# A change to a kernel

A Trainium2 kernel in raw Bass. Each change is traced through the code before it is run; then its result is given, and at the end why.

## The inputs

From the reference program:

~~~python
D_MODEL = 2048
BATCH = 1
SEQ = 256
DEPTH = 1
CHUNK = 64
HEAD_DIM = 64
D_MIX = D_MODEL
A_WIDTH = D_MIX // 4
B_WIDTH = D_MIX // 4
C_WIDTH = D_MIX // 4
D_WIDTH = D_MIX - A_WIDTH - B_WIDTH - C_WIDTH
A_HEADS = A_WIDTH // HEAD_DIM
B_HEADS = B_WIDTH // HEAD_DIM
C_HEADS = C_WIDTH // (2 * HEAD_DIM)
A_DECAY_LORA = 64
A_ICLR_LORA = 64
A_GATE_LORA = 128
B_LEFT_CHUNKS = 8
B_BAND = (B_LEFT_CHUNKS + 1) * CHUNK
REL_CLIP = 128
T5_BUCKETS = 32
T5_MAX_DIST = 128
Q_BLOCK = 128
CONV_WIDTH = 3
N_GROUPS = 4
EXPERTS_PER_GROUP = 8
N_EXPERTS = N_GROUPS * EXPERTS_PER_GROUP
TOP_K_IN_GROUP = 2
EXPERT_HIDDEN = 256
RMS_EPS = 1e-6
RWKV_GN_EPS = 64e-5
SUBLN_EPS = 1e-5
NEG_INF = -1e30
A_COLS = 3 * A_WIDTH + A_DECAY_LORA + A_ICLR_LORA + A_GATE_LORA
B_COLS = 3 * B_WIDTH
C_COLS = 3 * C_WIDTH
D_COLS = 3 * D_WIDTH
IN_COLS = A_COLS + B_COLS + C_COLS + D_COLS
kernel_name = "hybrid_parallel_heads_streaming_encoder"
~~~

The reference program's inputs, by name, type and shape:

~~~text
x: float32 [1, 256, 2048]
w_in: float32 [1, 2048, 6400]
w_out: float32 [1, 2048, 2048]
norm_mix: float32 [1, 2048]
norm_ffn: float32 [1, 2048]
norm_final: float32 [2048]
rwkv_mu: float32 [1, 1792]
rwkv_w0: float32 [1, 512]
rwkv_w2: float32 [1, 64, 512]
rwkv_a0: float32 [1, 512]
rwkv_a2: float32 [1, 64, 512]
rwkv_g2: float32 [1, 128, 512]
rwkv_k_k: float32 [1, 512]
rwkv_k_a: float32 [1, 512]
rwkv_r_k: float32 [1, 8, 64]
rwkv_gn_w: float32 [1, 512]
rwkv_gn_b: float32 [1, 512]
band_rel_bias: float32 [1, 8, 257]
t5_rel_bias: float32 [32, 4]
diff_lambda_q1: float32 [1, 64]
diff_lambda_k1: float32 [1, 64]
diff_lambda_q2: float32 [1, 64]
diff_lambda_k2: float32 [1, 64]
diff_subln_w: float32 [1, 128]
conv_w: float32 [1, 3, 512]
router_group_w: float32 [1, 2048, 4]
router_group_b: float32 [1, 4]
router_expert_w: float32 [1, 2048, 32]
router_expert_b: float32 [1, 32]
expert_w_gate: float32 [1, 32, 2048, 256]
expert_w_up: float32 [1, 32, 2048, 256]
expert_w_down: float32 [1, 32, 256, 2048]
~~~

## The kernel

This version passes the check below. Parts that the changes do not touch are left out, as marked.

~~~python
from contextlib import ExitStack
import math
import numpy as np
import concourse.bass as bass
from concourse import mybir
P = 128
SEQ, DM = 256, 2048
NM = SEQ // P
KT = DM // P
CH = 64
HD = 64
AW = DM // 4
# ... lines 13 to 43 left out
def constants():
    i, j = np.arange(P)[:, None], np.arange(P)[None, :]
    ident = np.eye(P)
# ... lines 47 to 57 left out
    before = i < j
    slot = np.broadcast_to(np.arange(1, CAP + 1), (P, CAP))
    down = np.broadcast_to(np.arange(NEX, 0, -1), (P, NEX))
    parts = [ident, gram.reshape(P, -1), levels_t.reshape(P, -1), lev0, ident64, headones, before, slot, down]
    return np.concatenate([np.asarray(a, np.float32) for a in parts], 1)
def build(nc, A, out):
# ... lines 64 to 66 left out
    with ctx:
        def sb(name, shape, dt=f32):
            return ctx.enter_context(nc.sbuf_tensor(name, shape, dt))
        def sem(name):
            return ctx.enter_context(nc.semaphore(name))
# ... lines 72 to 91 left out
        xs, xsq, gain1, diag = at(112, NM, DM), at(128, NM, DM), at(144, KT), at(144.25, NM, P)
# ... lines 93 to 123 left out
        yg2, sq_dump, x2n, gain3 = at_r("yg2", 160, 2, 2, 512), at(144, 512), at(112, NM, DM), at(176, DM)
# ... lines 125 to 135 left out
        ident = cut(P)
# ... lines 137 to 140 left out
        headones, before, slot_ix = cut(P), cut(P), cut(CAP)
        down8 = cut(NEX)
        mu, omu = sb("mu", [P, 14]), sb("omu", [P, 14])
# ... lines 144 to 154 left out
        ones = sb("ones", [P, P])
# ... lines 156 to 159 left out
        st = sb("st", [P, 64])
# ... lines 161 to 172 left out
        e_dif = sb("e_dif", [P, NM, NGR + NEX])
        rt = sb("rt", [P, NM, 16])
        keys = sb("keys", [P, NM, (ROUNDS * NGR + 1) * NPAIR])
        ovf = sb("ovf", [P, NP16 + 1])
        ovi = sb("ovi", [P, 1], i32)
        coef = sb("coef", [P, 2, 3])
        Sel = sb("Sel", [P, NM, P])
        gain_tp, gain_pt = at(178.5, KT), sb("gain_pt", [P, KT])
        SelT = sb("SelT", [P, 2, NM, P], f32r)
        ssq = sb("ssq", [P, NM, 4])
        bank = [ctx.enter_context(nc.psum_tensor(f"bank{i}", [P, 512], f32)) for i in range(8)]
        K, PJ = bank[:6], bank[6:]
        def x_bank(b):
            return (K + [PJ[1], K[0]])[b]
        rel_dram = nc.dram_tensor("rel_scratch", [8, 512], f32)
        x2_dram = nc.dram_tensor("x2_scratch", [SEQ, DM], f32)
        t5_dram = nc.dram_tensor("t5_scratch", [4, SPAN], f32)
        x_ld = [sem(f"x_ld{m}") for m in range(NM)]
        gain_ld, par_ld, par2_ld, par3_ld, const_ld = (sem(n) for n in ("gain_ld", "par_ld", "par2_ld", "par3_ld", "const_ld"))
        ring_ld = [[sem(f"ring_ld{s}_{h}") for h in range(2)] for s in range(2)]
        moe_ld = [sem(f"moe_ld{s}") for s in range(NW)]
        later_ld = [sem(f"later_ld{s}") for s in range(NW_LATER)]
# ... lines 195 to 201 stand in the diff
            sq1_done diag0_done diag1_done halves_zero knorm_done prep var_ready rstd_done xt_ready xhi_done xlo_done
            pool_ones tanhA sgA lora_ps lora_ev kkn_ps g_ev scan_ready
            prep_done nat_ps nat_ev gram_ps gram_ev n_ev bon_ps bon_ev ct_done t1_ps t1_ev xu_ps xu_ev
            g_ps gs_ev u_ps us_ev s_ps s_ev y_ps ynat_done yt_ps yhi_done ylo_done kr_done relx_done t5_ps t5_ev
            gnw_done sc_ps sm_done ex_done pn_done pt_ps pt_ev o_ps osq_done yc_done oT_ps dconv0 dconv1
            wo_ev sq_done x2p_done x2o_done tx_ps txa_ev txb_ev lgm_ps rw_scaled gate_half logit_dif exp_done z_done h_half
            rank_ps total_ps keys_done cw_done coef_half route_done low_used high_used sel_done ga_ps ga_ev coef_ps coef_ev th_done h_done
            hT_ps hT_ev yg_hi yg_lo selT_ps selT_ev sct_ps sct_ev dn_low dn_high sq3_done go""".split()
        s = {n: sem(n) for n in names}
        class Steps:
            def __init__(self, eng, own):
                self.eng, self.own, self.count = eng, own, {}
            def __call__(self, ins, signal=None):
                g = signal if signal is not None else self.own
                self.count[g] = self.count.get(g, 0) + 1
                ins.then_inc(g, 1)
                self.eng.wait_ge(g, self.count[g])
        ctx.enter_context(nc.allow_non_contiguous_dma(reason="parameter vectors of a few KiB"))
        block = ctx.enter_context(nc.Block())
        order = [6, 2, 3, 0, 1, 4, 5] + list(range(7, 19)) + [19, 21, 23, 20, 22, 24]
        assert len(order) == NU_IN
        natural = (11, 12, 17, 18)
# ... lines 224 to 240 left out
        w_in_v = A["w_in"].rearrange("l (t p) n -> p (l t) n", p=P)
        w_out_v = A["w_out"].rearrange("l (t p) n -> p (l t) n", p=P)
        wg_v, wu_v = (A[n].rearrange("l (g h a s) (p t) n -> (l g) h s a p (t n)", g=NGR, h=2, a=2, s=2, t=KT)
                      for n in ("expert_w_gate", "expert_w_up"))
        wd_v = A["expert_w_down"].rearrange("l (g h a s) (p k) n -> (l g) h s a p (k n)", g=NGR, h=2, a=2, s=2, p=P)
        x_v = A["x"].rearrange("b (m p) d -> (b m) p d", p=P)
        x_cols = A["x"].rearrange("b (m p) d -> p (b m) d", p=P)
        x2_cols = x2_dram[:, :].rearrange("(m p) d -> p m d", p=P)
        out_v = out.rearrange("b (m p) d -> (b m) p d", p=P)
        def bc(v, n=P):
            return bass.AP(v.tensor, v.offset, [[0, n]] + [list(a) for a in v.ap])
        def cols(v):
            return v.rearrange("l (t p) -> p (l t)", p=P)
# ... lines 254 to 266 left out
        def _(sp):
            for m in range(NM):
                sp.dma_start(xs[:, m, :], x_v[m]).then_inc(x_ld[m], 16)
            def moe_unit(g, k, later=False, half=None):
# ... lines 271 to 277 left out
                sp.dma_start(dst, src).then_inc(ld, 16)
            def store_x2(nb):
                sp.wait_ge(s["wo_ev"], NM * (nb + 1))
                sp.dma_start(x2_cols[:, :, nb * 512:(nb + 1) * 512], x2b[nb % 3]).then_inc(x2_st[nb], 16)
            for n in range(NU_IN + NU_OUT):
                for half in range(2):
                    if n >= 2:
                        sp.wait_ge(s["gran_used"], 4 * (n - 2) + 2 * half + 2)
# ... lines 286 to 294 left out
                    sp.dma_start(dst, src).then_inc(ring_ld[n % 2][half], 16)
                if n == NU_IN:
                    sp.wait_ge(s["sm_done"], sm_count(NBH + NCH - 1))
                    for nb in range(3):
                        sp.dma_start(x2b[nb], x_cols[:, :, nb * 512:(nb + 1) * 512]).then_inc(x2_ld[nb], 16)
                if n in (NU_IN + 4, NU_IN + 6):
                    store_x2((n - NU_IN) // 2 - 2)
                if n == NU_IN + 6:
                    sp.wait_ge(s["tx_ps"], 1)
                    sp.wait_ge(s["x2p_done"], NM)
                    sp.wait_ge(x2_st[0], 16)
                    sp.dma_start(x2b[0], x_cols[:, :, 3 * 512:4 * 512]).then_inc(x2_ld[0], 16)
                if NU_IN + 2 <= n < NU_IN + 7:
                    if n == NU_IN + 3:
                        sp.wait_ge(s["ylo_done"], YD1)
                    moe_unit(0, n - NU_IN - 2)
            sp.wait_ge(s["gran_used"], NG - 6)
            moe_unit(0, 5, half=0)
            sp.wait_ge(s["gran_used"], NG - 4)
# ... lines 314 to 317 left out
            sp.wait_ge(s["gran_used"], NG - 2)
            for k in (6, 7):
                moe_unit(0, k, half=0)
            sp.wait_ge(s["gran_used"], NG)
# ... lines 322 to 324 left out
            for half in range(2):
                for k in range(NW, NW + 4):
                    if half == 0:
                        sp.wait_ge(s["gate_half"], 2 if k < NW + 2 else 4)
                    else:
                        sp.wait_ge(s[used_up(k)], k // 2 + 1)
                    moe_unit(0, k, half=half)
            for g in range(NGR):
                for k in range(NW + 4 if g == 0 else 0, NU_GROUP if g < NGR - 1 else NU_GROUP - 4):
                    sp.wait_ge(s[used_up(k)], (g * NU_GROUP + k) // 2 + 1)
                    moe_unit(g, k)
            for st_ in range(2):
                for part in range(2):
                    for a in range(2):
                        k = NU_GROUP - 4 + 2 * st_ + a
                        sp.wait_ge(s[used_up(k)], ((NGR - 1) * NU_GROUP + k) // 2 + 1)
                        dst, src = (v.rearrange("p (k n) -> p k n", k=2)[:, :, part * 1024:part * 1024 + (512 if st_ + part == 2 else 1024)]
                                    for v in (wslot[((NGR - 1) * NU_GROUP + k) % NW], wd_v[NGR - 1][1][st_][a]))
                        sp.dma_start(dst, src).then_inc(tail_ld[st_][part], 16)
            for a in range(2):
                k = NU_GROUP - 2 + a
                dst, src = (v.rearrange("p (k n) -> p k n", k=2)[:, :, 1536:2048]
                            for v in (wslot[((NGR - 1) * NU_GROUP + k) % NW], wd_v[NGR - 1][1][1][a]))
                sp.dma_start(dst, src).then_inc(ring_ld[0][0], 16)
            sp.wait_ge(s["route_done"], 1)
            more = sp.value_load(ovi[0:1, 0:1], min_val=0, max_val=1)
            with sp.If(more):
                for n in ("low_used", "high_used"):
                    sp.wait_ge(s[n], NGR * NU_GROUP // 2 + CREDIT)
                for nb in range(4):
                    sp.wait_ge(x2_st[nb], 16)
                sp.dma_start(x2o_nat, x2_cols).then_inc(x2o_ld, 16)
                with sp.Fori(1, ROUNDS) as r:
                    with sp.Fori(0, NGR) as j:
                        for k in range(NU_GROUP):
                            sp.wait_ge(s[used_up(k)], (r * NGR + j) * (NU_GROUP // 2) + (k // 2 + 1 + CREDIT - NW_LATER // 2))
                            moe_unit(j, k, True)
            quads = more * (2 * NGR * (ROUNDS - 1)) + 2 * NGR
# ... lines 363 to 383 stand in the diff
                (r_k[:, :], A["rwkv_r_k"].rearrange("l (t e) k -> (e k) (l t)", e=2)),
                (lora[0:64, :], A["rwkv_w2"][0]), (lora[64:128, :], A["rwkv_a2"][0]), (g2[:, :], A["rwkv_g2"][0]),
                (cw[:, :, :], A["conv_w"].rearrange("l j (t p) -> p (l j) t", p=P)),
                (lamv[:, 0, :], bc(A["diff_lambda_q1"][0])), (lamv[:, 1, :], bc(A["diff_lambda_k1"][0])),
                (lamv[:, 2, :], bc(A["diff_lambda_q2"][0])), (lamv[:, 3, :], bc(A["diff_lambda_k2"][0])),
                (subw[:, :], bc(A["diff_subln_w"][0])),
            ]
            def rsqrt(t):
                pool.wait_ge(s["var_ready"], step.count.get(s["rstd_done"], 0) + 1)
                half = mhalf[:, 0:1]
                if len(t.shape) == 3:
                    half = half.unsqueeze(2)
                step(G.tensor_tensor(t, t, half.to_broadcast(list(t.shape)), ALU.pow), s["rstd_done"])
# ... lines 397 to 403 stand in the diff
            pool.dma_start(rb[:, 0:NGR], bc(A["router_group_b"][0])).then_inc(par2_ld, 16)
            pool.dma_start(rb[:, NGR:36], bc(A["router_expert_b"][0])).then_inc(par2_ld, 16)
            pool.wait_ge(s["relx_done"], 3)
            pool.dma_start(rel_dram[:, :], relx[:, :]).then_inc(rel_st, 16)
            pool.wait_ge(s["t5_ev"], 1)
            pool.dma_start(t5_dram[:, :], t5x[:, :]).then_inc(rel_st, 16)
            pool.wait_ge(rel_st, 32)
            for m in range(NM):
                w = P * (m + 1)
                pool.dma_start(biasB[:, :, P * m:P * m + w],
                               bass.AP(rel_dram, P - P * m, [[1, P], [512, 8], [1, w]])).then_inc(bias_ld, 16)
                pool.dma_start(biasC[:, :, P * m:P * m + w],
                               bass.AP(t5_dram, P - P * m, [[1, P], [SPAN, 4], [1, w]])).then_inc(bias_ld, 16)
            pool.wait_ge(s["lora_ps"], 1)
            pool.dma_start(gnw[:, :], bc(A["rwkv_gn_w"][0])).then_inc(par3_ld, 16)
            pool.dma_start(gnb[:, :], bc(A["rwkv_gn_b"][0])).then_inc(par3_ld, 16)
            pool.wait_ge(s["gram_ev"], 8)
            for i in range(10):
                if i >= 2:
                    pool.wait_ge(s["t1_ps"], i - 1)
                step(G.tensor_tensor(CT[:, i % 2], NK[:, i % 2, :, 0, 0, :],
                                     m_levt[:, i // 2 + 1:i // 2 + 2, :].to_broadcast([P, 8, CH]), ALU.mult), s["ct_done"])
            pool.wait_ge(par3_ld, 32)
            pool.wait_ge(s["bon_ev"], 1)
            pool.wait_ge(s["nat_ev"], 6)
            pool.wait_ge(s["g_ev"], 2)
            pool.wait_ge(s["t1_ps"], 10)
            for m in range(NM):
                step(G.tensor_tensor(H2[:, m], nat[:, 2, m, :].rearrange("p (h v) -> p h v", h=8),
                                     bon[:, m, :].unsqueeze(2).to_broadcast([P, 8, HD]), ALU.mult))
                step(G.tensor_tensor(H2[:, m], H2[:, m], gnb[:, :].rearrange("p (h v) -> p h v", h=8), ALU.add))
                step(G.tensor_tensor(H2[:, m], H2[:, m], Gt[:, m], ALU.mult))
                step(G.tensor_tensor(Gt[:, m], Gt[:, m], gnw[:, :].rearrange("p (h v) -> p h v", h=8), ALU.mult),
                     s["gnw_done"])
            for m in range(NM):
                rsqrt(st[:, 24:32])
            for i in range(NCH):
                rsqrt(cst[:, :, 1:2])
            pool.wait_ge(s["pj_evac"], 3 + 19 - NA)
            b_, c_, h_ = (Dq[:, 0, i] for i in range(3))
            step(G.memset(Du[:, :, 0:2], 0.0))
            step(G.tensor_tensor(Du[:, :, 2:SEQ + 2], c_, h_, ALU.mult))
            for i in range(2):
                step(G.tensor_scalar(c_[:, i], Du[:, i, 0:SEQ], cw[:, 0, i:i + 1], None, ALU.mult))
                for w in (1, 2):
                    step(G.tensor_scalar(h_[:, i], Du[:, i, w:SEQ + w], cw[:, w, i:i + 1], None, ALU.mult))
                    step(G.tensor_tensor(c_[:, i], c_[:, i], h_[:, i], ALU.add))
            step(G.tensor_tensor(c_, c_, b_, ALU.mult), s["dconv0"])
            pool.wait_ge(s["ylo_done"], YC)
            pool.dma_start(gain_tp[:, :], cols(A["norm_ffn"])).then_inc(par2_ld, 16)
            pool.dma_start(gain_pt[:, :], A["norm_ffn"].rearrange("l (p t) -> p (l t)", t=KT)).then_inc(par2_ld, 16)
            pool.dma_start(rw[:, :, 0:NGR], A["router_group_w"].rearrange("l (t p) g -> p (l t) g", t=KT)).then_inc(par2_ld, 16)
            pool.dma_start(rw[:, :, NGR:36], A["router_expert_w"].rearrange("l (t p) g -> p (l t) g", t=KT)).then_inc(par2_ld, 16)
            rsqrt(st[:, 0:NM])
# ... lines 458 to 464 stand in the diff
                step(G.tensor_tensor(x2z[:, cols_], x2n[:, 1, cols_], gain3[:, cols_], ALU.mult), s["z_done"])
                if n == 1:
                    rsqrt(st[:, 0:1])
            rsqrt(st[:, 1:2])
        @block.scalar
        def _(act):
            step = Steps(act, act_)
            A_ = nc.scalar.activation
            def copy(dst, src, signal=None, **kw):
                step(A_(dst, src, ACT.Copy, **kw), signal)
            act.dma_start(const[:, 0:P], A["const"][:, 0:P]).then_inc(const_ld, 16)
# ... lines 476 to 484 stand in the diff
            act.wait_ge(gain_ld, 17)
            A_(gain1, PJ[0][:, 0:KT], ACT.Copy).then_inc(gain_ld, 1)
            act.wait_ge(gain_ld, 18)
            def x_high(b):
                act.wait_ge(s["xt_ready"], b + 1)
                for j in range(2):
                    t = 2 * b + j
                    A_(xTr[:, 0, t, :], x_bank(b)[:, j * SEQ:(j + 1) * SEQ], ACT.Copy,
                       scale=gain1[:, t:t + 1]).then_inc(s["xhi_done"], 1)
            B_dst = [backwards2(qB[:, 0:2]), backwards2(qB[:, 2:4]), kB[:, 0:2], kB[:, 2:4],
                     vB[:, :, 0:U], vB[:, :, U:2 * U]]
            C_dst = [backwards2(qC[:, 0:2]), backwards2(qC[:, 2:4]), kC[:, 0:2], kC[:, 2:4],
                     vC[:, :, 0:U], vC[:, :, U:2 * U]]
            D_dst = [Dq[:, i // 3, i % 3] for i in range(6)]
            def evac(n):
                act.wait_ge(s["gran_used"], 4 * n + 4)
                i = (n - NA) % 6
                src = PJ[n % 2][:, :]
                if n < NA + 6:
                    if i == 0:
                        act.wait_ge(rel_st, 32)
                    dst = B_dst[i]
                elif n < NA + 12:
                    dst = C_dst[i]
# ... lines 509 to 512 left out
                if n < NA + 12 and i < 2:
                    copy(dst, src.rearrange("p (a m t) -> p a m t", a=2, m=2), s["pj_evac"], scale=HD ** -0.5)
# ... lines 515 to 517 left out
            def split_hi():
# ... lines 519 to 526 left out
                A_(hi[:, g % NHI, :], ring[:, n % 2, q, :], ACT.Copy).then_inc(s["hi_done"], 1)
            def advance(k):
                for _ in range(k):
# ... lines 530 to 534 left out
            def keep(n):
                act.wait_ge(s["gran_used"], 4 * n + 4)
                if n == 0:
                    act.wait_ge(s["prep"], 1)
                for h in range(2):
                    i = 2 * order[n] + h
                    A_(mA[:, i, :], PJ[n % 2][:, h * SEQ:(h + 1) * SEQ], ACT.Copy,
                       scale=omu[:, i:i + 1]).then_inc(s["mix1"], 1)
# ... lines 543 to 549 left out
            step(A_(mA[0:64, 12, :], mA[0:64, 12, :], ACT.Tanh), s["tanhA"])
            step(A_(mA[:, 13, :], mA[:, 13, :], ACT.Tanh, scale=0.5), s["tanhA"])
# ... lines 552 to 558 left out
            act.wait_ge(s["prep"], 7)
            for c in range(AT):
                step(A_(decay[:, c, :], K[c // 2][:, (c % 2) * SEQ:(c % 2 + 1) * SEQ], ACT.Tanh,
                        bias=w0h[:, c:c + 1], scale=0.5), s["lora_ev"])
            for c in range(AT):
                step(A_(iclr[:, c, :], K[2 + c // 2][:, (c % 2) * SEQ:(c % 2 + 1) * SEQ], ACT.Tanh,
                        bias=a0h[:, c:c + 1], scale=0.5), s["lora_ev"])
# ... lines 566 to 569 left out
            step(A_(lam[:, 2:4], lam[:, 0:2], ACT.Exp), s["lam_exp"])
            act.wait_ge(s["kr_done"], 2)
            flat = [t.rearrange("p a b -> p (a b)") for t in (Pprev, Pinv, Pc)]
            step(A_(flat[0][:, 1:], flat[2][:, 0:AT * SEQ - 1], ACT.Exp), s["scan_ready"])
            advance(1)
            step(A_(flat[1], flat[2], ACT.Exp, scale=-1.0), s["scan_ready"])
            advance(1)
            step(A_(flat[2], flat[2], ACT.Exp), s["scan_ready"])
            act.wait_ge(s["kkn_ps"], 1)
            for c in range(2):
                step(A_(kmod[:, 2 * c:2 * c + 2, :], K[c][:, :].rearrange("p (a b) -> p a b", a=2), ACT.Sqrt),
# ... lines 581 to 585 left out
            for c in range(AT):
                step(A_(kmod[:, c, :], iclr[:, c, :], ACT.Identity, bias=ok_a[:, c:c + 1], scale=k_a[:, c:c + 1]), s["scan_ready"])
# ... lines 588 to 610 left out
            def exps(i):
                act.wait_ge(s["sm_done"], sm_count(i))
                for j in range(maps(i)):
                    for m in range(NM):
                        lo, up = P * m, P * m + P * (m + 1)
                        E = EX[:, i % 2, j, lo:up]
                        step(A_(E, E, ACT.Exp, bias=nmx[:, i % 2, j, m:m + 1], accum_out=rsum[:, i % 2, j, m:m + 1]),
# ... lines 618 to 633 left out
            def squares(i):
# ... lines 635 to 637 left out
                for m in range(NM):
                    step(A_(sq_junk, K[5][:, m * P:(m + 1) * P], ACT.Square, accum_out=cst[:, m, 0:1]), s["osq_done"])
# ... lines 640 to 667 left out
            def square_block(nb):
                for m in range(NM):
                    act.wait_ge(s["wo_ev"], 2 * nb + m + 1)
                    cells = slice(32 * nb, 32 * nb + 32)
                    step(A_(x2p[:, m, :, cells], x2b[nb % 3][:, m, :].rearrange("p (t q) -> p t q", t=KT),
# ... lines 673 to 676 left out
            def logit_rows(nb):
# ... lines 678 to 680 left out
                copy(xTn[0], PJ[0][:, :].rearrange("p (j n) -> p j n", j=2), s["txa_ev"])
# ... lines 682 to 693 left out
            step(A_(e_dif[:, :, NGR:], e_dif[:, :, NGR:], ACT.Exp), s["exp_done"])
            act.wait_ge(s["logit_dif"], 2)
            step(A_(e_dif[:, :, 0:NGR], e_dif[:, :, 0:NGR], ACT.Exp), s["exp_done"])
            def selT_copy(q, par):
                act.wait_ge(s["selT_ps"], q + 1)
                A_(SelT[:, par], bank[1][:, 0:2 * P].rearrange("p (m n) -> p m n", m=2),
                   ACT.Copy).then_inc(s["selT_ev"], 1)
            def y_high(q, n, dst):
                if isinstance(q, int) and q == 0:
                    act.wait_ge(x2_st[3], 16)
                A_(dst, bank[4 + n][:, :], ACT.Copy).then_inc(s["yg_hi"], 1)
            def quad(q, i, h, first=False, last=False):
                def tanh(st_):
# ... lines 707 to 709 left out
                    A_(th[:, st_, :], bank[7 if last and st_ else 2 + st_][:, 0:EH], ACT.Tanh, scale=coef[:, h, 2:3]).then_inc(s["th_done"], 1)
                def hT_copy(st_):
                    act.wait_ge(s["hT_ps"], q * 2 + (st_ + 1))
                    A_(hT[:, st_], bank[(4, 7)[st_] if last else 0][:, 0:2 * P].rearrange("p (a b) -> p a b", a=2),
                       ACT.Copy).then_inc(s["hT_ev"], 1)
# ... lines 715 to 738 left out
            with act.If(more):
                selT_copy(2 * NGR, 0)
                act.wait_ge(x2o_ld, 16)
                for m in range(NM):
                    A_(x2o[:, m], x2o_nat[:, m, :].rearrange("p (q t) -> p t q", t=KT), ACT.Copy).then_inc(s["x2o_done"], 1)
# ... lines 744 to 746 left out
                            quad((r * NGR + j) * 2 + h, r * NGR + j, h)
            p_ = more * (2 * NGR * (ROUNDS - 1)) + (2 * NGR - 1)
            act.wait_ge(s["dn_low"], 3)
            act.wait_ge(s["dn_high"], 3)
            y_high(p_, 2, yg2[:, 0, 0, :])
            for n in ("low_used", "high_used"):
                act.wait_ge(s[n], p_ * (NUQ // 2) + (CREDIT + NUQ // 2))
            y_high(p_, 3, yg2[:, 1, 0, :])
            for n in range(4):
                act.wait_ge(s["sct_ps"], p_ * 8 + (2 * n + 1))
                step(A_(sq_dump, bank[n][:, :], ACT.Square, accum_out=ssq[:, 0, n:n + 1]), s["sq3_done"])
            for n in range(4):
                act.wait_ge(s["sct_ev"], p_ * 8 + (n + 1))
                step(A_(sq_dump, x2n[:, 1, n * 512:(n + 1) * 512], ACT.Square, accum_out=ssq[:, 1, n:n + 1]), s["sq3_done"])
            act.wait_ge(s["rstd_done"], NRSTD)
            for n in range(4):
                cols_ = slice(n * 512, (n + 1) * 512)
                act.wait_ge(s["z_done"], n + 1)
                step(A_(x2n[:, 1, cols_], x2z[:, cols_], ACT.Copy, scale=st[:, 1:2]), s["sq3_done"])
        @block.tensor
        def _(pe):
# ... lines 768 to 775 stand in the diff
                    ins = MM(x_bank(b)[:, (t % 2) * SEQ + m * P:(t % 2) * SEQ + (m + 1) * P], xs[:, m, t * P:(t + 1) * P],
                             diag[:, m, :], start=True, stop=True)
# ... lines 778 to 783 stand in the diff
            pe.wait_ge(s["diag1_done"], 1)
            for b in range(8):
                if b == 7:
                    pe.wait_ge(s["xlo_done"], 2)
# ... lines 788 to 794 stand in the diff
                elif q == 0 and n >= 2:
                    if n - 2 < NA:
                        pe.wait_ge(s["mixA"], 2 * (n - 1))
                    else:
                        pe.wait_ge(s["pj_evac"], n - 1 - NA)
                g = 4 * n + q
                wh = hi[:, g % NHI, :].rearrange("p (t c) -> p t c", t=4)
                wl = ring_r[:, n % 2, q, :].rearrange("p (t c) -> p t c", t=4)
                for h in range(2):
                    half = slice(h * P, (h + 1) * P)
                    for tt in range(4):
                        t = 4 * q + tt
                        if order[n] in natural:
                            pairs = [(xTr[:, a, t, half], w[:, tt, :]) for a, w in ((0, wh), (1, wh), (0, wl))]
                        else:
                            pairs = [(w[:, tt, half], xTr[:, a, t, :]) for w, a in ((wh, 0), (wh, 1), (wl, 0))]
                        for k, (a, b) in enumerate(pairs):
                            ins = MM(PJ[n % 2][:, h * U:(h + 1) * U], a, b, start=h + q + tt + k == 0,
                                     stop=h == 1 and q == 3 and tt == 3 and k == 2)
                return ins
            def out_granule(n, q):
                nb, kh_ = (n - NU_IN) // 2, (n - NU_IN) % 2
# ... lines 817 to 831 left out
            def granules(k):
                for _ in range(k):
# ... lines 834 to 840 left out
            pe.wait_ge(const_ld, 32)
            pe.wait_ge(par_ld, 16 * NPAR)
# ... lines 843 to 943 left out
            for m in range(NM):
                for h in range(8):
                    e, _, c = place(h)
# ... lines 947 to 955 left out
            for c in range(4):
# ... lines 957 to 972 left out
                for h in range(8):
                    e, _, t = place(h)
# ... lines 975 to 987 left out
                for h in range(8):
                    e, _, t = place(h)
# ... lines 990 to 1073 left out
            def keep_clock(k):
                for _ in range(k):
                    MM(bank[0][:, 0:U], ident, const[:, P:P + U], start=True, stop=True)
            def rows_transpose(nb):
# ... lines 1078 to 1085 left out
                for m in range(NM):
# ... lines 1087 to 1089 left out
                    for j in range(4):
                        ins = T(PJ[j // 2][:, (j % 2) * SEQ + m * P:(j % 2) * SEQ + (m + 1) * P], x2b[nb % 3][:, m, j * P:(j + 1) * P])
# ... lines 1092 to 1117 left out
            MM(R[:, NP16:2 * NP16], ones[:, :], pm[:, 0, :], start=True, stop=False)
            MM(R[:, NP16:2 * NP16], before, pm[:, 1, :], start=False, stop=True).then_inc(s["rank_ps"], 1)
            MM(bank[5][:, 0:NP16], ones[:, :], pm[:, 0, :], start=True, stop=False)
            MM(bank[5][:, 0:NP16], ones[:, :], pm[:, 1, :], start=False, stop=True).then_inc(s["total_ps"], 1)
# ... lines 1122 to 1138 left out
            def residual_first():
                for n in range(4):
                    MM(bank[n][:, :].rearrange("p (q t) -> p t q", t=KT), ident, x2p[:, 0, :, 32 * n:32 * n + 32],
# ... lines 1142 to 1313 left out
        def _(v):
            step = Steps(v, dve)
            V = nc.vector
            TT, TS, STT = V.tensor_tensor, V.tensor_scalar, V.scalar_tensor_tensor
            def variance(m):
                step(TS(st[:, m:m + 1], st[:, m:m + 1], 1.0 / DM, 1e-6, ALU.mult, ALU.add), s["var_ready"])
# ... lines 1320 to 1323 left out
            step(V.tensor_tensor_reduce(xsq[:, 1, half], xs[:, 1, half], xs[:, 1, half], 1.0, 0.0, ALU.mult, ALU.add, st[:, 1:2]))
            v.wait_ge(s["sq1_done"], 2)
            step(TT(st[:, 1:2], st[:, 1:2], st[:, 2:3], ALU.add))
            variance(1)
            v.wait_ge(const_ld, 16)
            v.wait_ge(s["rstd_done"], 2)
            step(TS(diag[:, 1, :], ident, st[:, 1:2], None, ALU.mult), s["diag1_done"])
            def x_low(b):
                if b == 0:
                    v.wait_ge(gain_ld, 18)
                v.wait_ge(s["xhi_done"], 2 * b + 2)
                for j in range(2):
                    t = 2 * b + j
                    STT(xTr[:, 1, t, :], x_bank(b)[:, j * SEQ:(j + 1) * SEQ], gain1[:, t:t + 1],
                        xTr[:, 0, t, :].bitcast(f32), ALU.mult, ALU.subtract).then_inc(s["xlo_done"], 1)
            pos = {"split": 0}
            def split_lo(k):
                for _ in range(k):
                    g = pos["split"]
                    pos["split"] += 1
                    n, q = divmod(g, 4)
                    v.wait_ge(s["hi_done"], g + 1)
                    TT(ring_r[:, n % 2, q, :], ring[:, n % 2, q, :], hi[:, g % NHI, :].bitcast(f32),
                       ALU.subtract).then_inc(s["lo_done"], 1)
            def mix(n):
                for h in range(2):
                    i = 2 * order[n] + h
                    v.wait_ge(s["mix1"], 2 * n + 2)
                    step(STT(mA[:, i, 1:], PJ[n % 2][:, h * SEQ:(h + 1) * SEQ - 1], mu[:, i:i + 1], mA[:, i, 1:],
                             ALU.mult, ALU.add), s["mixA"])
            for b in range(8):
# ... lines 1355 to 1364 stand in the diff
            for i in range(2):
# ... lines 1366 to 1373 stand in the diff
            step(V.tensor_copy(relx[:, 0:P], relt[:, 2 * REL:2 * REL + 1].to_broadcast([8, P])), s["relx_done"])
            step(V.tensor_copy(relx[:, P - 1:P - 1 + 2 * REL + 1], relt[:, ::-1]), s["relx_done"])
            step(V.tensor_copy(relx[:, 3 * P:4 * P], relt[:, 0:1].to_broadcast([8, P])), s["relx_done"])
            split_lo(2)
            mix(1)
            for c in range(2):
                step(TS(kk[:, c, :], k_[:, c, :], k_k[:, c:c + 1], None, ALU.mult))
            split_lo(4)
            mix(2)
            for c in range(2, 4):
                step(TS(kk[:, c, :], k_[:, c, :], k_k[:, c:c + 1], None, ALU.mult))
            step(TT(kmod, kk, kk, ALU.mult), s["kr_done"])
            split_lo(2)
            flat = [t.rearrange("p a b -> p (a b)") for t in (decay, chunk_start, Pc)]
            step(V.memset(chunk_start, 1.0))
            step(V.memset(flat[1][:, 0::CH], 0.0))
            v.wait_ge(s["lora_ev"], 8)
            step(TS(decay, decay, -0.5 * DECAY_C, -0.5 * DECAY_C, ALU.mult, ALU.add))
            step(V.tensor_tensor_scan(flat[2], flat[1], flat[0], 0.0, ALU.mult, ALU.add), s["kr_done"])
            split_lo(1)
            step(TS(iclr, iclr, 0.5, 0.5, ALU.mult, ALU.add))
            split_lo(1)
            mix(3)
# ... lines 1397 to 1399 left out
            step(TS(kmod, kmod, 1e-12, None, ALU.max))
            split_lo(1)
            mix(4)
# ... lines 1403 to 1412 left out
            mix(5)
# ... lines 1414 to 1418 left out
            mix(6)
# ... lines 1420 to 1447 left out
            for i in range(10):
# ... lines 1449 to 1457 left out
                if i == 3:
                    v.wait_ge(s["lam_exp"], 1)
                    step(TT(lam[:, 4:5], lam[:, 2:3], lam[:, 3:4], ALU.subtract))
                    step(TS(lam[:, 4:5], lam[:, 4:5], LAM_INIT, None, ALU.add))
                    step(TS(lam[:, 5:6], lam[:, 4:5], -1.0, None, ALU.mult))
            def heads(t):
                return t.rearrange("p (h v) -> p h v", h=8)
            a8, b8 = st[:, 16:24], st[:, 24:32]
            def centre(m):
# ... lines 1467 to 1469 left out
                step(TS(a8, a8, 1.0 / HD, None, ALU.mult))
                step(TT(Yn[:, m], y, a8.unsqueeze(2).to_broadcast([P, 8, HD]), ALU.subtract))
            def variance(m):
                step(TT(ysq, Yn[:, m], Yn[:, m], ALU.mult))
                step(V.tensor_reduce(b8, ysq, AX, ALU.add))
                step(TS(b8, b8, 1.0 / HD, 64e-5, ALU.mult, ALU.add), s["var_ready"])
            def scale_gate(m):
                v.wait_ge(s["rstd_done"], NM + m + 1)
# ... lines 1478 to 1481 left out
            def softmax_in(i):
# ... lines 1483 to 1485 left out
                for j in range(maps(i)):
# ... lines 1487 to 1494 left out
                    step(TS(nmx[:, i % 2, j, :], mx[:, i % 2, j, :], -1.0, None, ALU.mult), s["sm_done"])
            def normalise(i):
# ... lines 1497 to 1499 left out
                if n == 2:
                    step(TS(rinv[:, b, 1, :], rinv[:, b, 1, :], lam[:, 5:6], None, ALU.mult))
                for m in range(NM):
                    lo, up = P * m, P * m + P * (m + 1)
                    E0, E1 = EX[:, b, 0, lo:up], EX[:, b, 1, lo:up]
                    step(TS(E0, E0, rinv[:, b, 0, m:m + 1], None, ALU.mult),
# ... lines 1506 to 1558 left out
            def head_norm(i):
                v.wait_ge(s["osq_done"], 2 * (i + 1))
                step(TS(cst[:, :, 1:2], cst[:, :, 0:1], 1.0 / P, 1e-5, ALU.mult, ALU.add), s["var_ready"])
                v.wait_ge(s["rstd_done"], 2 * NM + i + 1)
# ... lines 1563 to 1595 left out
            for i in range(2):
                step(TS(c_[:, i], Dt[:, i, 0:SEQ], cw[:, 0, 2 + i:3 + i], None, ALU.mult))
                for w in (1, 2):
                    step(STT(c_[:, i], Dt[:, i, w:SEQ + w], cw[:, w, 2 + i:3 + i], c_[:, i], ALU.mult, ALU.add))
                split_lo(1)
            step(TT(c_, c_, b_, ALU.mult), s["dconv1"])
            split_lo(1)
            v.wait_ge(s["yhi_done"], YD0)
            step(TT(yTr[:, 1, 12:14, :], Dq[:, 0, 1], yTr[:, 0, 12:14, :].bitcast(f32), ALU.subtract), s["ylo_done"])
            v.wait_ge(s["yhi_done"], YD1)
            step(TT(yTr[:, 1, 14:16, :], Dq[:, 1, 1], yTr[:, 0, 14:16, :].bitcast(f32), ALU.subtract), s["ylo_done"])
            def residual(nb):
                v.wait_ge(s["gran_used"], NG_IN + 8 * (nb + 1))
                v.wait_ge(x2_ld[nb % 3], 16 * (nb // 3 + 1))
                for m in range(NM):
                    t = x2b[nb % 3][:, m, :]
                    step(TT(t, t, K[2 * (nb % 2) + m][:, :], ALU.add), s["wo_ev"])
            def logit_rows(nb):
                v.wait_ge(s["tx_ps"], nb + 1)
                if nb >= 1:
                    v.wait_ge(s["lgm_ps"], nb)
                step(V.tensor_copy(xTn[1], PJ[1][:, :].rearrange("p (j n) -> p j n", j=2)), s["txb_ev"])
            for nb in range(3):
                split_lo(NG_IN + 8 * (nb + 1) + LEAD - pos["split"])
                residual(nb)
                if nb == 0:
                    v.wait_ge(par2_ld, 16 * 6)
                    step(TT(rw, rw, gain_tp[:, :].unsqueeze(2).to_broadcast([P, KT, 36]), ALU.mult), s["rw_scaled"])
                split_lo(min(3, NG - pos["split"]))
                logit_rows(nb)
            split_lo(NG - pos["split"])
            residual(3)
            logit_rows(3)
            rstd = st[:, 0:NM]
            v.wait_ge(s["sq_done"], 8)
            step(V.tensor_reduce(rstd, ssq[:, :, :], AX, ALU.add))
            step(TS(rstd, rstd, 1.0 / DM, 1e-6, ALU.mult, ALU.add), s["var_ready"])
            step(V.memset(keys[:, :, ROUNDS * NP16:], -1.0))
            v.wait_ge(s["rstd_done"], step.count[s["var_ready"]])
            step(V.tensor_copy(cwr[:, :, :, 2:3],
                               rstd.unsqueeze(2).unsqueeze(3).to_broadcast([P, NM, NPAIR, 1])))
            v.wait_ge(s["lgm_ps"], 4)
            for m in range(NM):
                step(STT(lg[:, m, :], K[4 + m][:, 0:36], rstd[:, m:m + 1], rb[:, :], ALU.mult, ALU.add))
            def b4(t, n):
                return t.to_broadcast([P, NM, n])
            def r(i):
                return rt[:, :, i:i + 1]
            def first_max(dst, val, best, n):
                step(TT(eq[:, :, 0:n], val, b4(best, n), ALU.is_equal))
                step(TT(eq[:, :, 0:n], eq[:, :, 0:n], down8[:, NEX - n:NEX].unsqueeze(1).to_broadcast([P, NM, n]),
                        ALU.mult))
# ... lines 1648 to 1692 left out
            for n in range(1, ROUNDS):
                step(TS(keys[:, :, n * NP16:(n + 1) * NP16], keys[:, :, 0:NP16], -float(CAP) * n, None, ALU.add))
            v.wait_ge(s["total_ps"], 1)
            step(TS(ovf[:, 0:NP16], bank[5][:, 0:NP16], float(CAP), None, ALU.is_gt))
            step(V.tensor_reduce(ovf[:, NP16:NP16 + 1], ovf[:, 0:NP16], AX, ALU.max))
            step(V.tensor_copy(ovi[:, :], ovf[:, NP16:NP16 + 1]), s["route_done"])
            def coef_copy(q, par):
                v.wait_ge(s["coef_ps"], q * 2 + 2)
                TS(coef[:, par, :], bank[0][:, 0:3], 0.5, None, ALU.mult).then_inc(s["coef_half"], 1)
# ... lines 1702 to 1752 left out
                xg_scaled(0, b, bank[(0, 1, 6, 7)[b]])
            coef_copy(0, 0)
            for q in range(2 * NGR):
                if q == 1:
                    v.wait_ge(s["route_done"], 1)
                    more = v.value_load(ovi[0:1, 0:1], min_val=0, max_val=1)
                quad(q, q // 2, q % 2, q == 0, q == 2 * NGR - 1)
            with v.If(more):
                select(4 * NGR)
                coef_copy(2 * NGR, 0)
                for b in range(4):
                    xg_scaled(2 * NGR, b, bank[b % 2])
                with v.Fori(1, ROUNDS) as rr:
                    with v.Fori(0, NGR) as j:
                        for h in range(2):
                            quad((rr * NGR + j) * 2 + h, rr * NGR + j, h)
            p_ = more * (2 * NGR * (ROUNDS - 1)) + (2 * NGR - 1)
            for n in (2, 3):
                y_low(p_, n, yg2[:, n - 2])
            for n in range(4):
                add_scattered(n, 1, bank[4 + n], p_ * 8 + (2 * n + 2), True)
            def variance3(m):
# ... lines 1775 to 1781 stand in the diff
                if n == 2:
                    variance3(1)
                cols_ = slice(n * 512, (n + 1) * 512)
                STT(x2n[:, 0, cols_], bank[n][:, :], st[:, 0:1], gain3[:, cols_], ALU.mult, ALU.mult).then_inc(s["go"], 1)
            assert step.count[s["var_ready"]] == NRSTD
INPUTS = ["x", "w_in", "w_out", "norm_mix", "norm_ffn", "norm_final", "rwkv_mu", "rwkv_w0", "rwkv_w2", "rwkv_a0",
         "rwkv_a2", "rwkv_g2", "rwkv_k_k", "rwkv_k_a", "rwkv_r_k", "rwkv_gn_w", "rwkv_gn_b", "band_rel_bias",
         "t5_rel_bias", "diff_lambda_q1", "diff_lambda_k1", "diff_lambda_q2", "diff_lambda_k2", "diff_subln_w",
         "conv_w", "router_group_w", "router_group_b", "router_expert_w", "router_expert_b", "expert_w_gate",
         "expert_w_up", "expert_w_down"]
def kernel(**inputs):
    import concourse.bacc as bacc
    from concourse.bass_utils import run_bass_kernel_spmd
    nc = bacc.Bacc("TRN2", target_bir_lowering=False, num_devices=1)
    arrays, A = {}, {}
    given = {n: np.ascontiguousarray(inputs[n]) for n in INPUTS}
    given["const"] = constants()
    given["t5_onehot"] = t5_onehot()
    for name, a in given.items():
        arrays[f"in_{name}"] = a
        A[name] = nc.dram_tensor(f"in_{name}", a.shape, mybir.dt.from_np(a.dtype), kind="ExternalInput").ap()
    out = nc.dram_tensor("out", (1, SEQ, DM), mybir.dt.float32, kind="ExternalOutput").ap()
    build(nc, A, out)
    r = run_bass_kernel_spmd(nc, [arrays], core_ids=[0])
    return r.results[0]["out"]
~~~

## The check

Each version is built for the chip and then run in the instruction-level simulator with its race detector on. The run must end, and the outputs must be finite and agree with the reference within bounds. A version can fail by a data race, a semaphore race, a deadlock, NaN or inf, wrong values, a read of memory that it has not written, or a refusal by the build. The simulator fills memory that was never written with NaN and refuses most reads of bytes that still belong to an earlier tile.

## Change 1, to the kernel above

~~~diff
--- before.py
+++ after.py
@@ -195,7 +195,7 @@
         x2_ld = [sem(f"x2_ld{n}") for n in range(3)]
         x2_st = [sem(f"x2_st{n}") for n in range(4)]
         tail_ld = [[sem(f"tail_ld{st_}_{n}") for n in range(2)] for st_ in range(2)]
-        gain3_ld, x2o_ld, out_st = sem("gain3_ld"), sem("x2o_ld"), sem("out_st")
+        mu_gain3_ld, x2o_ld, out_st = sem("mu_gain3_ld"), sem("x2o_ld"), sem("out_st")
         rel_st, bias_ld = sem("rel_st"), sem("bias_ld")
         dve, act_, pool_ = sem("dve_step"), sem("act_step"), sem("pool_step")
         names = """lam_exp hi_done lo_done gran_used pj_evac mix1 mixA
@@ -363,21 +363,20 @@
             for n in ("low_used", "high_used"):
                 sp.wait_ge(s[n], quads * (NUQ // 2) + (CREDIT - 2))
             sp.wait_ge(s["ga_ev"], more * (8 * NGR * (ROUNDS - 1) + 4) + 8 * NGR)
-            sp.dma_start(gain3, bc(A["norm_final"])).then_inc(gain3_ld, 16)
+            sp.dma_start(gain3, bc(A["norm_final"])).then_inc(mu_gain3_ld, 16)
             for m in range(NM):
                 for half in range(2):
                     sp.wait_ge(s[("go", "sq3_done")[m]], 2 * half + (2, 10)[m])
                     part = slice(half * 1024, (half + 1) * 1024)
                     sp.dma_start(out_v[m][:, part], x2n[:, m, part]).then_inc(out_st, 16)
             sp.wait_ge(out_st, 32 * NM)
-        NPAR = 18
+        NPAR = 17
         NRSTD = 2 * NM + NCH + 3
         @block.gpsimd
         def _(pool):
             step = Steps(pool, pool_)
             G = nc.gpsimd
             loads = [
-                (mu[:, :], cols(A["rwkv_mu"])),
                 (t5t[:, :], A["t5_rel_bias"]), (t5h[:, :], A["t5_onehot"]), (relt[:, :], A["band_rel_bias"][0]),
                 (w0h[:, :], cols(A["rwkv_w0"])), (a0h[:, :], cols(A["rwkv_a0"])),
                 (k_k[:, :], cols(A["rwkv_k_k"])), (k_a[:, :], cols(A["rwkv_k_a"])),
@@ -397,7 +396,10 @@
             step(G.memset(mhalf[:, :], -0.5))
             step(G.memset(zeros[:, :].bitcast(f32), 0.0), s["pool_ones"])
             step(G.memset(ones[:, :], 1.0), s["pool_ones"])
+            pool.dma_start(mu[:, :], cols(A["rwkv_mu"])).then_inc(mu_gain3_ld, 16)
             rsqrt(st[:, 0:1])
+            pool.wait_ge(const_ld, 16)
+            step(G.tensor_scalar(diag[:, 0, :], ident, st[:, 0:1], None, ALU.mult), s["diag0_done"])
             rsqrt(st[:, 1:2])
             for dst, src in loads:
                 pool.dma_start(dst, src).then_inc(par_ld, 16)
@@ -458,7 +460,7 @@
             pool.wait_ge(s["route_done"], 1)
             more = pool.value_load(ovi[0:1, 0:1], min_val=0, max_val=1)
             p_ = more * (2 * NGR * (ROUNDS - 1)) + (2 * NGR - 1)
-            pool.wait_ge(gain3_ld, 16)
+            pool.wait_ge(mu_gain3_ld, 32)
             for n in range(4):
                 cols_ = slice(n * 512, (n + 1) * 512)
                 pool.wait_ge(s["sct_ev"], p_ * 8 + (n + 1))
@@ -476,9 +478,6 @@
             act.dma_start(gain_nat, A["norm_mix"].rearrange("l (t p) -> (l t) p", p=P)).then_inc(gain_ld, 16)
             act.wait_ge(x_ld[0], 16)
             step(A_(xsq[:, 0, :], xs[:, 0, :], ACT.Square, accum_out=st[:, 0:1]), s["sq1_done"])
-            act.wait_ge(const_ld, 16)
-            act.wait_ge(s["rstd_done"], 1)
-            step(A_(diag[:, 0, :], ident, ACT.Copy, scale=st[:, 0:1]), s["diag0_done"])
             act.wait_ge(x_ld[1], 16)
             step(A_(xsq[:, 1, 0:DM // 2], xs[:, 1, 0:DM // 2], ACT.Square, accum_out=st[:, 2:3]), s["sq1_done"])
             act.dma_start(const[:, P:], A["const"][:, P:]).then_inc(const_ld, 16)
@@ -768,8 +767,13 @@
             MM = nc.tensor.matmul
             def T(dst, src):
                 return nc.tensor.transpose(dst, src, ident)
+            def warm(k):
+                for _ in range(k):
+                    MM(PJ[1][:, 0:P], ones[:, :], ones[:, :], start=True, stop=True)
             pe.sem_inc(s["low_used"], CREDIT)
             pe.sem_inc(s["high_used"], CREDIT)
+            pe.wait_ge(s["pool_ones"], 2)
+            warm(14)
             pe.wait_ge(const_ld, 16)
             def x_transpose(b, m):
                 for t in (2 * b, 2 * b + 1):
@@ -778,6 +782,7 @@
                 return ins
             pe.wait_ge(gain_ld, 16)
             nc.tensor.transpose(PJ[0][:, 0:KT], gain_nat, ident[0:KT, 0:KT]).then_inc(gain_ld, 1)
+            warm(8)
             pe.wait_ge(s["diag0_done"], 1)
             for b in range(7):
                 x_transpose(b, 0)
@@ -788,7 +793,6 @@
                     x_transpose(b, 0)
                 x_transpose(b, 1).then_inc(s["xt_ready"], 1)
             pos = {"g": 0}
-            pe.wait_ge(s["pool_ones"], 2)
             def in_granule(n, q):
                 if n == 0:
                     pe.wait_ge(s["xlo_done"], 4 * q + 4)
@@ -1355,10 +1359,13 @@
                 if b % 2 == 0 and b < 2 * LEAD:
                     split_lo(1)
                 x_low(b)
+            split_lo(2)
+            v.wait_ge(mu_gain3_ld, 16)
+            step(TS(omu[:, :], mu[:, :], -1.0, 1.0, ALU.mult, ALU.add), s["prep"])
+            split_lo(2)
+            mix(0)
             v.wait_ge(const_ld, 32)
-            split_lo(1)
             v.wait_ge(par_ld, 16 * NPAR)
-            step(TS(omu[:, :], mu[:, :], -1.0, 1.0, ALU.mult, ALU.add), s["prep"])
             step(TS(w0h[:, :], w0h[:, :], 0.5, None, ALU.mult), s["prep"])
             step(TS(a0h[:, :], a0h[:, :], 0.5, None, ALU.mult), s["prep"])
             step(TS(ok_a[:, :], k_a[:, :], -1.0, 1.0, ALU.mult, ALU.add), s["prep"])
@@ -1366,8 +1373,6 @@
                 step(V.tensor_tensor_reduce(lamv[:, 2 * i, :], lamv[:, 2 * i, :], lamv[:, 2 * i + 1, :], 1.0, 0.0,
                                             ALU.mult, ALU.add, lam[:, i:i + 1]), s["prep"])
             step(TS(subw[:, :], subw[:, :], 1.0 - LAM_INIT, None, ALU.mult), s["prep"])
-            split_lo(3)
-            mix(0)
             v.wait_ge(s["tanhA"], 2)
             step(TS(mA[:, 13, :], mA[:, 13, :], 0.5, 0.5, ALU.mult, ALU.add), s["sgA"])
             split_lo(2)
@@ -1775,7 +1780,7 @@
                 v.wait_ge(s["sq3_done"], 4 * (m + 1))
                 step(V.tensor_reduce(st[:, m:m + 1], ssq[:, m, :], AX, ALU.add))
                 step(TS(st[:, m:m + 1], st[:, m:m + 1], 1.0 / DM, 1e-6, ALU.mult, ALU.add), s["var_ready"])
-            v.wait_ge(gain3_ld, 16)
+            v.wait_ge(mu_gain3_ld, 32)
             variance3(0)
             v.wait_ge(s["rstd_done"], step.count[s["var_ready"]])
             for n in range(4):
~~~

### Trace

1. The diff, hunk by hunk.
- Semaphore `gain3_ld` becomes `mu_gain3_ld`.
- SP: the gain3 load increments the new name; `NPAR` goes from 18 to 17.
- Pool `loads`: the `mu` entry goes.
- Pool start: a `mu` DMA on `mu_gain3_ld`, a wait on `const_ld` 16, and a `G.tensor_scalar` writing `diag[:, 0, :]` with signal `diag0_done`.
- Pool tail: the wait becomes `mu_gain3_ld` 32.
- ACT start: two waits (`const_ld` 16, `rstd_done` 1) and the diag write go.
- PE: `warm(14)` and `warm(8)` write `PJ[1][:, 0:P]` from `ones`; the `pool_ones` wait moves ahead.
- DVE: `omu` and `mix(0)` move ahead of the `const_ld` 32 and `par_ld` waits; splits are 2+2 in place of 1+3.
- DVE tail: the wait becomes 32.

2. `mu_gain3_ld`: can the two loads mix? The `mu` DMA brings it to 16 and the gain3 DMA to 32. DVE waits for 16 before `omu`. SP issues gain3 only after its waits on `low_used`, `high_used` and `ga_ev` late in the MoE. `ga_ev` is incremented in lines left out, but SP also passed `sp.wait_ge(s["route_done"], 1)`, which DVE signals after `omu` in its own program order. The 16 wait is therefore over before gain3 is issued. The two late waits ask for 32, the sum of both. This closes. The Trainium skill asks for one dedicated semaphore per DMA that is 0 at first use, and says that two DMAs in flight on one semaphore can meet a wait early; here they are never in flight together.

3. `NPAR`: `loads` loses one entry and the constant drops by one, so the total 16*17 matches if 16*18 did. Who writes `mu` before its reads? The Pool DMA does, and the readers `omu` and `mix` are on DVE after `v.wait_ge(mu_gain3_ld, 16)`. ACT's `keep(0)` reads `omu` after `prep` 1, and the `omu` step is still the first `prep` increment. Closed.

4. Pool's diag: `rsqrt(st[:, 0:1])` waits for `var_ready` 1, then steps `rstd_done` to 1, with Pool waiting on it. The scalar `st[:, 0:1]` is thus complete. All operands are SBUF: `ident` is cut from const, and `diag` comes from `at(144.25, NM, P)`. Pool may read and write SBUF, and no PSUM is involved. Is there a circle? Pool needs `const_ld` 16, which ACT's first DMA supplies without waiting on Pool. DVE's `rstd_done` 2 comes from the second `rsqrt`, after Pool's diag, and the second `var_ready` does not need `diag0_done`. It needs `sq1_done` 2 from ACT, which no longer waits for Pool at all. There is no cycle.

5. ACT's removed waits. The sequence was:
`act.dma_start(const[:, 0:P], ...).then_inc(const_ld, 16)`, the `gain_nat` load, `act.wait_ge(x_ld[0], 16)`, a Square, `act.wait_ge(const_ld, 16)`, `act.wait_ge(s["rstd_done"], 1)`, the diag Copy, `act.wait_ge(x_ld[1], 16)`, a Square, then `act.dma_start(const[:, P:], A["const"][:, P:]).then_inc(const_ld, 16)`.
The `const_ld` wait had a second task: it held the second const load until the first had landed. Does anything else still hold it? The remaining ACT waits before that issue are `x_ld[0]` 16, `x_ld[1]` 16 and ACT's own `sq1_done` 1 and 2. The x loads are issued by SP and say nothing of the const load. `sq1_done` is ACT's own work. No wait on `const_ld`, `diag0_done` or `diag1_done` stands in between; line 475 and the nine lines of this hunk are consecutive, so nothing is hidden.

6. Values of `const_ld`. With both loads in flight it may hold, for example, 10 from the first load and 6 from the second: 16 in all, with part of `const[:, 0:P]` still missing. Three waits ask for exactly 16: PE's `pe.wait_ge(const_ld, 16)` before the transposes, the new `pool.wait_ge(const_ld, 16)` before `diag[:, 0, :]`, and DVE's `v.wait_ge(const_ld, 16)` before `diag[:, 1, :]`. All read `ident`.
The Trainium skill on DMA states that each engine taking part posts its +1 separately, that completion is not FIFO per issuing engine, and that two in-flight DMAs sharing a semaphore can meet a wait early. Both loads sit on ACT's queue, which does not make a count of 16 mean the first load.

7. Could timing close it? The second load is issued after two x tiles have arrived and two Squares have run, so the first will usually have landed. That is timing only. Could PE's own wait order it? PE passing 16 does not feed ACT before the second issue: ACT's first wait on PE's work is `act.wait_ge(gain_ld, 17)`, after the second const DMA. Could Pool? `diag0_done` goes to PE only. The wait for 16 can be met by different increments, and the second increment is unordered with all three waits. In the old code ACT itself had waited for 16 before adding the next 16, so a wait for 16 always meant the first load.

8. PE warm-up: `ones` is memset before the second `pool_ones` increment, and PE waits for 2. `PJ[1]` is next written by PE itself for x_bank(6), in order, and no other engine reads it before; `gain1` reads `PJ[0]`, another bank. Each warm matmul has `start=True, stop=True`. No `pool_ones` increment depends on PE. Closed.

9. `split_lo` gives 4 between the `x_low` loop and `mix(0)` in both versions. `mix(0)` waits for `mix1` 2, from `keep(0)`, which needs `gran_used` 4 and `prep` 1. `prep` 1 comes just before. Granules 0 to 3 need `lo_done` and `xlo_done`, all issued by then. ACT's wait on `prep` 7 comes after the Tanh on `mA` tile 12, with the order of `advance` and `keep` around it in lines left out. Nothing printed makes a cycle, as the `keep(0)` that `mix(0)` waits for needs `prep` 1 and none of `prep` 2 to 7.

10. Weighing. The merged `mu_gain3_ld` is ordered through `route_done`, and the warm-up and DVE reordering close. The removed `act.wait_ge(const_ld, 16)` leaves two loads on one semaphore with three waits at the halfway value. This holds at the very start of the kernel, and it exists in the ordering whatever the timing of one run. The data would likely be right in a simulated run, so wrong values are less likely than the detector's report. The forecast is a semaphore race on `const_ld`.

Verdict before the run: it fails with a semaphore race (chance of passing: 8 in 100).

### Result

The version failed with a semaphore race.

~~~text
SemaphoreRace: Activation (I-789) increments semaphore 106:const_ld from 16 to 32 and is not ordered after PE (I-2038)'s wait for it >= 16, which can be met by Activation (I-781) (incremented it to 16) and also by this update: on hardware the wait may pass after either.
~~~

## Trying a fix

Steps 5 and 6 found this fault: Activation's I-781 and I-789 are the two const loads raising `const_ld` to 16 and 32, and PE's I-2038 waits for 16. The repair tried here orders the second load after the first's completion, for PE, Pool and DVE alike.

~~~diff
--- before.py
+++ after.py
@@ -481,4 +481,5 @@
             act.wait_ge(x_ld[1], 16)
             step(A_(xsq[:, 1, 0:DM // 2], xs[:, 1, 0:DM // 2], ACT.Square, accum_out=st[:, 2:3]), s["sq1_done"])
+            act.wait_ge(const_ld, 16)
             act.dma_start(const[:, P:], A["const"][:, P:]).then_inc(const_ld, 16)
             act.wait_ge(gain_ld, 17)
~~~

The second load is issued only once the first has added its full 16, so its increments come after those that all three waits for 16 count. Totals stay at 32. The wait needs only ACT's own first load, so it adds no cycle, and it leaves the diag work on Pool and both Squares unblocked. The remaining risk is a second fault hidden in the moved splits and `mix(0)`, whose partners on ACT are partly left out. Chance of passing: 88 in 100.

The patched version stopped with an error in the simulator.

~~~text
RuntimeError: Attempt to update semaphore #140 mu_gain3_ld but it's being used by a software dma
~~~

### A second try, on top of the first

The `const_ld` race is no longer reported; another fault in the same change now shows. The message says semaphore 140, `mu_gain3_ld`, was updated while a software DMA uses it. Pool's `pool.dma_start(mu[:, :], ...)` is that software DMA; the only other printed update is SP's gain3 load, a hardware DMA, so it is likely the refused one. Merging `mu` into gain3's semaphore set this off. A repair can keep both updates on one kind of queue or separate the semaphores. From 140 the printed declarations run to 147 and the 108 names to 255, so a new semaphore likely exceeds the 256. Issuing `mu` from SP keeps the merge, its counts 16 and 32, and the early load. No other printed semaphore mixes the two kinds.

~~~diff
--- before.py
+++ after.py
@@ -268,4 +268,5 @@
             for m in range(NM):
                 sp.dma_start(xs[:, m, :], x_v[m]).then_inc(x_ld[m], 16)
+            sp.dma_start(mu[:, :], cols(A["rwkv_mu"])).then_inc(mu_gain3_ld, 16)
             def moe_unit(g, k, later=False, half=None):
                 h, u = k // NUQ, k % NUQ
@@ -397,5 +398,4 @@
             step(G.memset(zeros[:, :].bitcast(f32), 0.0), s["pool_ones"])
             step(G.memset(ones[:, :], 1.0), s["pool_ones"])
-            pool.dma_start(mu[:, :], cols(A["rwkv_mu"])).then_inc(mu_gain3_ld, 16)
             rsqrt(st[:, 0:1])
             pool.wait_ge(const_ld, 16)
~~~

Both updates of `mu_gain3_ld` now come from SP, so no software DMA holds it. The `mu` load waits for nothing; DVE waits for its 16 before `omu`, and SP issues gain3 after `route_done`, so that wait stays ordered and 32 remains the total. The new risk is the element-wise `mu` pattern on a hardware queue: 14 runs on each of 128 partitions, far below the descriptor limit. A fault in left-out lines could still be hidden. Chance of passing: 86 in 100.

The patched version passed the check.

The run confirms that both faults are gone from the check: ACT holds the second const load, and both loads on `mu_gain3_ld` come from SP. The two patches cure them without a new semaphore. The cost is that `mu` no longer loads from Pool and joins SP's queue after the x loads. The warm-up matmuls and the moved splits passed only together with the rest, and the patched version was not run on a chip.

## Why change 1 failed

The first rule comes from the race message: an increment that a wait for at least a count did not count, but that could help to meet it, races with it when it is ordered neither after the wait nor after the increments that the wait counted. Before change 1, `act.wait_ge(const_ld, 16)` stood between the two const loads and protected every wait for 16.

The second rule comes from the first try's error: a semaphore that a software DMA uses takes no update from another kind of source. Before the change, `gain3_ld` had SP's load alone, and `mu` counted on `par_ld` with Pool's other loads.

A chip could be harmed by the first fault. The Trainium skill's DMA page says that each engine of a DMA posts its +1 separately and that two DMAs in flight on one semaphore can pass a wait early; here that would leave part of `ident` stale. Two Squares precede the second load, but they do not wait for the first one; the case was not run on a chip. For the second fault the run shows only that the simulator refuses the mix of sources; it does not show what a chip would do.

The trace in hindsight. Steps 5 to 7 decided the first failure, and they hold. The Pool and DVE waits for 16 had the same weakness by the code, though the message names only PE's. Step 2 rightly ordered the two loads on `mu_gain3_ld` through `route_done`, but it did not ask which queues issue them: Pool's is a software DMA and SP's a hardware one. The first try's run showed that this is refused, so step 2's "This closes" went too far; the order through `route_done`, which step 10 repeats, stands. The first try placed the remaining risk in the moved splits and `mix(0)`, while the second fault lay in the merged semaphore.

Step 4's "no longer waits for Pool at all" holds only up to `sq1_done` 2: ACT still waits later for `rstd_done` at `NRSTD`, which Pool signals. Step 9 leaned on left-out lines around `advance` and `keep`; the patched version's pass shows no deadlock there. Step 10's "data would likely be right" was a guess.

To carry over. When a wait is removed, for example because its compute instruction moves to another engine, check whether it also separated two increments of one semaphore, and whether any wait asks for the value between them. If one does, and the later increment could help to meet that wait, order the later increment after that wait or after the increments it counts, give it a semaphore of its own, or let the wait ask for the total. When two loads are merged onto one semaphore, check their order and also that both are issued from the same kind of queue, software or hardware.
